# A change to a kernel

A Trainium2 kernel in raw Bass. Each change is traced through the code before it is run; then its result is given, and at the end why.

## The inputs

From the reference program:

~~~python
D_MODEL = 1024
BATCH = 1
SEQ = 256
DEPTH = 2
N_MIXERS = 2
POOL_WINDOWS = (2, 4, 8, 16)
N_POOL_GROUPS = len(POOL_WINDOWS)
POOL_GROUP_DIM = D_MODEL // N_POOL_GROUPS
HEAD_DIM = 64
N_HEADS = D_MODEL // HEAD_DIM
DIL_CONFIGS = ((128, 1), (512, 4), (2048, 16))
N_DIL_GROUPS = len(DIL_CONFIGS)
ATTN_WIDTH = N_HEADS * HEAD_DIM
QKV_WIDTH = N_DIL_GROUPS * 3 * ATTN_WIDTH
D_FF = 2816
MACARON_WEIGHT = 0.5
ALPHA = (2.0 * DEPTH) ** 0.25
BETA = (8.0 * DEPTH) ** -0.25
LN_EPS = 1e-5
MASK_VALUE = -1e30
CTX_LEN = 256
GRID_W = 64
EPS = 1e-6
N_MOD = 9
FNET_GROUPS = 4
FNET_GROUP_DIM = 128
FNET_DIM = FNET_GROUPS * FNET_GROUP_DIM
NA_HEADS = 8
NA_HEAD_DIM = 64
NA_DIM = NA_HEADS * NA_HEAD_DIM
NA_KH = 8
NA_KW = 16
AB_IN_DIM = FNET_DIM + 3 * NA_DIM
AB_OUT_DIM = FNET_DIM + NA_DIM
MLA_HEADS = 8
MLA_NOPE = 128
MLA_ROPE = 64
MLA_V = 128
MLA_Q_RANK = 384
MLA_KV_RANK = 128
MLA_IN_DIM = MLA_Q_RANK + MLA_KV_RANK + MLA_ROPE
ROPE_BASE = 10000.0
Q_BLOCK = 128
def setup_inputs(seed=0):
    out = dict(first_inputs(seed))
    for name, value in second_inputs(seed + 1).items():
        if name != "x":
            out[name + "_2"] = value
    return out
def setup_inputs(seed=0):
    import zlib
    import numpy as np
    out = dict(_drawn_inputs(seed))
    spreads = {}
    factors = {'norm_g_2': 8.0,
     'ab_rpb_2': 8.0,
     'mla_g_q_2': 8.0,
     'mla_g_kv_2': 24.094,
     'final_g_2': 7.884}
    for name, (base, spread) in spreads.items():
        noise = np.random.default_rng([zlib.crc32(name.encode()), seed]).standard_normal(out[name].shape)
        drawn = base * np.exp(spread * noise) if base else spread * noise
        out[name] = jnp.asarray(drawn.astype(out[name].dtype))
    for name, factor in factors.items():
        out[name] = (out[name] * factor).astype(out[name].dtype)
    return out
~~~

## The kernel

This version passes the check below. Parts that the changes do not touch are left out, as marked.

~~~python
from contextlib import ExitStack
import numpy as np
import concourse.bass as bass
from concourse import mybir
F32 = mybir.dt.float32
F32R = mybir.dt.float32r
ALU = mybir.AluOpType
ACT = mybir.ActivationFunctionType
AX_X = mybir.AxisListType.X
P = 128
S = 256
D = 1024
DC = D // P
F = 2816
FC = F // P
DEPTH = 2
# ... lines 17 to 22 left out
NA_HEADS = 8
# ... lines 24 to 27 left out
N_MOD = 9
MODC = N_MOD * DC
GRID_W = 64
GRID_H = S // GRID_W
RPB_H, RPB_W = 15, 31
UNIT = 2048
RAW_SLOTS = 4
SPLIT_SLOTS = 3
H_CHUNKS = 24
FAR = 1e32
class Engine:
    def __init__(self, sem):
        self.sem, self.count, self.queue, self.seen = sem, 0, [], {}
    def wait(self, *marks):
        for mark in marks:
            if isinstance(mark, list):
                self.wait(*mark)
            elif mark is not None and self.seen.get(mark[0].name, 0) < mark[1]:
                self.seen[mark[0].name] = mark[1]
                self.queue.append(lambda e, m=mark: e.wait_ge(m[0], m[1]))
    def run(self, op, *marks):
        self.wait(*marks)
        self.count += 1
        self.queue.append(lambda e: op(e).then_inc(self.sem, 1))
        return (self.sem, self.count)
    def quiet(self, op, *marks):
        self.wait(*marks)
        self.queue.append(op)
    def dma(self, out, in_, slot, *marks):
        self.wait(*marks)
        slot[1] += 16
        self.queue.append(lambda e: e.dma_start(out, in_).then_inc(slot[0], 16))
        return (slot[0], slot[1])
# ... lines 61 to 63 left out
def build_program(nc, a, out):
    with ExitStack() as ctx:
        place = [nc.sbuf_base + (-nc.sbuf_base) % 64]
        def at(name, shape, dtype, offset):
            return nc.alloc_sbuf_tensor_at(name, shape, dtype, offset=offset)
        def room(nbytes):
            here = place[0]
            place[0] += nbytes + (-nbytes) % 64
            assert place[0] <= nc.sbuf_usable_end, (place, nc.sbuf_usable_end)
            return here
        def sb(name, shape, dtype=F32):
            return at(name, shape, dtype, room(4 * int(np.prod(shape[1:]))))
        m = {}
        m["x"] = sb("x", [P, DC, 2 * S])
        m["in_hi"] = sb("in_hi", [P, DC, 2 * S], F32R)
        m["in_lo"] = sb("in_lo", [P, DC, 2 * S], F32R)
        base = room(4 * 2 * H_CHUNKS * S)
        m["h_hi"] = at("h_hi", [P, H_CHUNKS * S], F32R, base)
        m["h_lo"] = at("h_lo", [P, H_CHUNKS * S], F32R, base + 4 * H_CHUNKS * S)
        m["work"] = at("work", [P, 2 * H_CHUNKS * S], F32, base)
        m["raw"] = [sb(f"raw{i}", [P, UNIT]) for i in range(RAW_SLOTS)]
        m["hi"] = [sb(f"hi{i}", [P, UNIT], F32R) for i in range(SPLIT_SLOTS)]
        m["lo"] = [sb(f"lo{i}", [P, UNIT], F32R) for i in range(SPLIT_SLOTS)]
        base = room(4 * DC * 2 * S)
        m["tmp"] = at("tmp", [P, DC * 2 * S], F32, base)
        m["latent"] = at("latent", [P, 2560], F32R, base + 4 * 1536)
        m["const"] = sb("const", [P, 2048])
        m["ident"] = sb("ident", [P, P])
        m["mean_w"] = sb("mean_w", [P, P])
        m["stat"] = sb("stat", [P, 4, 2 * S])
# ... lines 94 to 104 stand in the diff
        for i in range(RAW_SLOTS):
            sems[f"raw{i}"] = ctx.enter_context(nc.semaphore(f"raw{i}_landed"))
        for n in ("consts", "rows", "tokens", "context", "table", "rpb", "bias", "out"):
            sems[n] = ctx.enter_context(nc.semaphore(f"{n}_landed"))
        plan = []
        Program(nc, a, out, m, sems, plan, True).emit()
        program = Program(nc, a, out, m, sems, plan, False)
# ... lines 112 to 116 left out
        block.vector(program.dve.play)
        block.tensor(program.pe.play)
class Program:
    def __init__(self, nc, a, out, m, sems, plan, dry):
        self.nc, self.a, self.out, self.m, self.plan, self.dry = nc, a, out, m, plan, dry
# ... lines 122 to 131 stand in the diff
        self.norm_added, self.norm_sum = {}, {}
        self.norming = None
        self.in_read = None
        self.h_read = None
# ... lines 136 to 179 stand in the diff
        assert self.bank_free[b] != "held"
        self.pe.wait(self.bank_free[b])
        self.bank_free[b] = "held"
        return b, self.m["banks"][b]
    def mm(self, out, lhs, rhs, start=True, stop=True, mark=False):
        op = lambda e: e.matmul(out, lhs, rhs, start=start, stop=stop)
        return self.pe.run(op) if mark else self.pe.quiet(op)
    def mm3(self, out, w, x, start, stop, mark=False):
        self.mm(out, w[0], x[0], start=start, stop=False)
        self.mm(out, w[0], x[1], start=False, stop=False)
        return self.mm(out, w[1], x[0], start=False, stop=stop, mark=mark)
    def transpose(self, out, in_, mark=False):
        n = in_.shape[0]
        op = lambda e: e.transpose(out, in_, self.m["ident"][0:n, 0:n])
        return self.pe.run(op) if mark else self.pe.quiet(op)
    def project(self, w_dram, n_out, x, N, evacuate, backwards=False):
        K = w_dram.shape[0] // P
        view = w_dram.rearrange("(k p) n -> p k n", p=P)
        width = min(2 * P, n_out)
        for c0 in sorted(range(0, n_out, width), reverse=backwards):
            if self.norming and N == 2 * S:
                unit, hi, lo = self.weights(view[:, :, c0:c0 + width], ahead=SPLIT_SLOTS - 1)
                taken = self.start_product(unit, hi, lo)
            else:
                unit, hi, lo = self.weights(view[:, :, c0:c0 + width])
                taken = self.product(unit, hi, lo, width, K, x, N, self.advance if self.norming else None)
            for i, (b, ps, mark) in enumerate(taken):
                evacuate(c0 // P + i, b, ps, mark)
        return mark
    def project_gated(self, w_dram, layer, slot):
        x, x0, x1 = (self.stage_in(t0, n) for t0, n in ((0, 2 * S), (0, S), (S, S)))
        view = w_dram.rearrange("(k p) n -> p k n", p=P)
        residual = self.add_gated(layer, slot, (0, 1))
        def add(d, b, ps, mark):
            self.bank_free[b] = residual(d, ps, mark)
        self.project(w_dram[:, 0:D - 2 * P], D - 2 * P, x, 2 * S, add)
        unit, hi, lo = self.weights(view[:, :, D - 2 * P:])
        for s in (0, 1):
            residual = self.add_gated(layer, slot, (s,))
            taken = self.open_banks(2 * P)
            marks = self.accumulate(hi, lo, taken, DC, (x0, x1)[s], 0, S,
                                    self.start_norm if s else None)
            self.in_read = marks[1]
            for j in (0, 1):
                self.bank_free[taken[j][2]] = residual(DC - 2 + j, taken[j][3], marks[j])
        self.used[unit] = marks[1]
        self.advance()
    def open_banks(self, width):
        return [(j, min(P, width - j)) + self.bank() for j in range(0, width, P)]
    def accumulate(self, hi, lo, taken, K, x, t0, n, midway=None):
        marks = []
        for k in range(K):
# ... lines 232 to 234 left out
            for j, w, b, ps in taken:
                mark = self.mm3(ps[0:w, t0:t0 + n], (hi[:, k, j:j + w], lo[:, k, j:j + w]), x_k,
                                k == 0, k == K - 1, mark=k == K - 1)
                if k == K - 1:
                    marks.append(mark)
        return marks
    def product(self, unit, hi, lo, width, K, x, N, midway=None):
        taken = self.open_banks(width)
        marks = self.accumulate(hi, lo, taken, K, x, 0, N, midway)
        self.used[unit] = marks[-1]
        return [(t[2], t[3], mark) for t, mark in zip(taken, marks)]
    def start_product(self, unit, hi, lo):
        taken = self.open_banks(2 * P)
        self.accumulate(hi, lo, taken, DC, self.stage_in(0, S), 0, S, self.advance)
        marks = self.accumulate(hi, lo, taken, DC, self.stage_in(S, S), S, S)
        self.used[unit] = marks[-1]
        return [(t[2], t[3], mark) for t, mark in zip(taken, marks)]
# ... lines 252 to 257 left out
    def stage_in(self, lo_t, n):
        hi, lo = self.m["in_hi"], self.m["in_lo"]
        streams = range(lo_t // S, (lo_t + n) // S)
        def chunk(k):
            ready = self.in_ready[k]
            self.pe.wait([ready[s] for s in streams] if isinstance(ready, dict) else ready)
            return hi[:, k, lo_t:lo_t + n], lo[:, k, lo_t:lo_t + n]
        return chunk
    def setup(self):
        m, a, act, dve, pe, sync, pool = self.m, self.a, self.act, self.dve, self.pe, self.sync, self.pool
        tok = m["tmp"][:, :].rearrange("p (s t d) -> p s t d", s=2, t=2)
# ... lines 269 to 274 stand in the diff
            [(0, "norm_g_2", 48), (48, "pool_scale", 8), (56, "final_g_2", 8), (64, "mla_g_q_2", 3),
             (67, "mla_g_kv_2", 1), (68, "c_2", 8), (76, "c_ctx_2", 8)],
            [(0, "ada_b_2.0", 72)],
            [(0, "ada_b_2.1", 72)],
        ]
        n_rows, landed = [], None
        for g, parts in enumerate(plan):
            for r0, name, n in parts:
                src = a[name]
                landed = act.dma(rows[r0:r0 + n, g * P:(g + 1) * P], src, self.slot["rows"])
            n_rows.append(r0 + n)
        self.context_landed = act.dma(tok[:, 1, :, :], a["ctx_2"].rearrange("b (t p) d -> p (b t) d", p=P),
                                      self.slot["context"])
        self.const_tables = act.dma(m["const"][:, :], a["k_block1"], self.slot["table"])
        pe.wait(consts)
        self.transpose_in(tok[:, 0], x_in, 0)
        pe.wait(landed)
        self.col = {}
        b, ps = self.bank()
        for g, n in enumerate(n_rows):
            mark = self.transpose(ps[:, g * P:g * P + n], rows[0:n, g * P:(g + 1) * P], mark=g == 3)
            for r0, name, k in plan[g]:
                self.col[name] = g * P + r0
        read = act.run(lambda e: e.activation(m["cols"][:, 0:96], ps[:, 0:96], ACT.Copy), mark)
        read = act.run(lambda e: e.activation(m["cols"][:, 128:212], ps[:, 128:212], ACT.Copy))
        for g in (2, 3):
            read = act.run(lambda e, g=g: e.activation(
                m["cols"][:, g * P:g * P + 72], ps[:, g * P:g * P + 72], ACT.Copy))
        self.bank_free[b] = read
# ... lines 304 to 321 stand in the diff
        for d in range(DC):
            b, ps = self.bank()
            for t in range(2):
                mark = self.transpose(ps[:, t * P:(t + 1) * P], tok[:, t, d * P:(d + 1) * P], mark=t == 1)
            x = m["x"][:, d, t0:t0 + S]
            done = self.dve.run(lambda e, x=x, ps=ps: e.tensor_copy(x, ps[:, 0:S]), mark)
            self.bank_free[b] = self.x_ready[stream * DC + d] = done
            if stream == 0:
                self.in_ready.append(self.split_act(d, t0, x, done))
        self.tmp_read = self.tmp_read + [mark]
    def split_act(self, d, t0, x, mark, n=S):
# ... lines 333 to 385 stand in the diff
        gate, up = (w.rearrange("(k p) n -> p k n", p=P) for w in (w_gate, w_up))
        down = w_down.rearrange("(f p) n -> p f n", p=P)
        h_hi, h_lo = (m[k][:, :].rearrange("p (f t) -> p f t", t=N) for k in ("h_hi", "h_lo"))
        room = H_CHUNKS * S // N
# ... lines 390 to 392 left out
        for first, last in groups:
            h_ready = {}
            for f0 in range(first, last, 2):
                products = start(gate[:, :, 0:2 * P], up[:, :, 0:2 * P]) if start and f0 == 0 else []
                for w in (gate, up)[len(products):]:
                    if self.norming:
                        unit, hi, lo = self.weights(w[:, :, 0:2 * P], ahead=SPLIT_SLOTS - 1)
                        products.append(self.start_product(unit, hi, lo))
# ... lines 401 to 408 stand in the diff
                    (bg, g, g_mark), (bu, u, u_mark) = products[0][f - f0], products[1][f - f0]
                    s = gates[:, f % 2, 0:N]
                    h32 = gates[:, 2 + f % 2, 0:N]
                    dh, dl = h_hi[:, f - first, :], h_lo[:, f - first, :]
                    slot_read = split_h[-2:-1] if len(split_h) > 1 else self.stat_read
                    silu = act.run(lambda e, s=s, g=g: e.activation(s, g[:, 0:N], ACT.Silu), g_mark,
                                   slot_read)
                    self.bank_free[bg] = silu
                    prod = dve.run(lambda e, s=s, u=u, o=h32: e.scalar_tensor_tensor(
                        o, s, 0.5, u[:, 0:N], ALU.mult, ALU.mult), silu, u_mark, slot_read)
                    self.bank_free[bu] = prod
                    hi_w = act.run(lambda e, o=dh, i=h32: e.activation(o, i, ACT.Copy), prod, self.h_read)
                    lo_w = dve.run(lambda e, o=dl, i=h32, h=dh: e.tensor_tensor(
# ... lines 422 to 429 stand in the diff
            if last == FC:
                act.quiet(lambda e: e.preload_act_table_set("natural_log_exp_and_others"))
            if before_down:
                before_down()
            parts = [(f, min(f + 8, last)) for f in range(first, last, 8)]
            by_stream = DC - 2 if N == 2 * S and last == FC else DC
            for d0 in range(0, by_stream, 2):
                taken = [self.bank(), self.bank()]
                for f0, f1 in parts:
                    unit, hi, lo = self.weights(down[:, f0:f1, d0 * P:d0 * P + 2 * P])
                    for d in range(2):
                        for f in range(f0, f1):
                            pe.wait(*h_ready[f])
                            mark = self.mm3(taken[d][1][:, 0:N],
                                            (hi[:, f - f0, d * P:d * P + P], lo[:, f - f0, d * P:d * P + P]),
                                            (h_hi[:, f - first, :], h_lo[:, f - first, :]),
                                            f == first, f == last - 1, mark=f == f1 - 1)
                        if f1 == last:
# ... lines 448 to 453 stand in the diff
                         for i, (f0, f1) in enumerate(parts)]
                for s in (0, 1):
                    taken = [self.bank(), self.bank()]
                    for (f0, f1), (unit, hi, lo) in zip(parts, units):
                        for d in range(2):
                            for f in range(f0, f1):
                                mark = self.mm3(
                                    taken[d][1][:, 0:S],
                                    (hi[:, f - f0, d * P:d * P + P], lo[:, f - f0, d * P:d * P + P]),
                                    [h[:, f - first, s * S:s * S + S] for h in (h_hi, h_lo)],
                                    f == first, f == last - 1, mark=f == f1 - 1)
                            if f1 == last:
                                b, ps = taken[d]
                                self.bank_free[b] = residual(by_stream + d, ps, mark, True, (s,))
                        if s == 1:
                            self.used[unit] = mark
                            if f0 == parts[0][0]:
# ... lines 471 to 473 left out
    def add_scaled(self, t0):
        def residual(d, ps, mark, last=True):
            x = self.m["x"][:, d, t0:t0 + S]
            done = self.dve.run(lambda e: e.scalar_tensor_tensor(
                x, x, ALPHA, ps[:, 0:S], ALU.mult, ALU.add), mark, self.x_ready[d])
            self.x_ready[d] = done
            self.feed_norm(d)
            return done
        return residual
    def add_gated(self, layer, slot, streams):
        def residual(d, ps, mark, last=True, part=streams):
            for s in part:
                x = self.m["x"][:, d, s * S:s * S + S]
                gate = self.m["mod"][:, layer, slot * DC + d, s:s + 1]
                p = ps[:, (s - part[0]) * S:(s - part[0] + 1) * S]
                done = self.dve.run(lambda e, x=x, g=gate, p=p: e.scalar_tensor_tensor(
                    x, p, g, x, ALU.mult, ALU.add), mark, self.x_ready[s * DC + d], self.mod_ready[layer])
                self.x_ready[s * DC + d] = done
            if last:
                self.feed_norm(d, part)
            return done
        return residual
    def norm_of(self, kind, streams=(0,), norming=None):
        self.norm = (kind, streams, norming)
    def feed_norm(self, d, streams=(0,)):
        m, act, dve = self.m, self.act, self.dve
        kind, all_streams, _ = self.norm
        t0, N = streams[0] * S, S * len(streams)
# ... lines 502 to 504 left out
        added_before = [self.norm_added.get(s) for s in streams]
        if kind == "rms":
            total = tmp[:, 0, t0:t0 + N]
            free = [self.tmp_read, self.norm_chunk_read.get(d)]
            added = act.run(lambda e: e.activation(tmp[:, d, t0:t0 + N], x[:, d, :], ACT.Square), ready, free)
            if d:
                added = dve.run(lambda e: e.tensor_tensor(total, total, tmp[:, d, t0:t0 + N], ALU.add), added,
                                added_before)
        elif d:
            total = tmp[:, 0, S:2 * S]
            first = x[:, 0, :] if d == 1 else total
            added = dve.run(lambda e: e.tensor_tensor(total, first, x[:, d, :], ALU.add), ready,
# ... lines 517 to 523 left out
    def mean_of(self, stream, total):
        b, ps = self.bank()
        self.pe.wait(self.norm_added[stream], self.mean_ready)
        mark = self.mm(ps[:, 0:S], self.m["mean_w"][:, :], total, mark=True)
        self.norm_sum[stream] = (b, ps, mark)
        self.norm_chunk_read = {}
    def inv_root(self, b, ps, N, mark, factor, eps, silu_next=False, t0=0, meanwhile=None):
# ... lines 531 to 534 left out
        self.bank_free[b] = var
# ... lines 536 to 544 left out
    def layer_norm(self, index, permuted=False, split=True, meanwhile=None):
# ... lines 546 to 549 left out
        b, ps, mark = self.norm_sum[0]
        b2, ps2 = self.bank()
        step = 2
        for r0 in range(0, DC, step):
            r = slice(r0, r0 + step)
            mean = ps[:, 0:S][:, None, :].broadcast_to([P, step, S])
# ... lines 556 to 558 left out
            pe.wait(sq)
# ... lines 560 to 562 left out
        self.bank_free[b] = sub
# ... lines 564 to 569 left out
        for d in range(DC):
            gain = m["cols"][:, self.col["ln_gain"] + index * DC + d:][:, 0:1]
            bias = m["cols"][:, self.col["ln_bias"] + index * DC + d:][:, 0:1]
# ... lines 573 to 635 left out
    def rms_both(self, layer, i, shift, scale):
# ... lines 637 to 641 left out
        b, ps, mark0 = self.norm_sum[0]
# ... lines 643 to 649 left out
        b, ps, mark1 = self.norm_sum[1]
# ... lines 651 to 653 left out
        done = self.rms_chunks(layer, shift, 1, range(DC), ready, root1, mark1)
        self.stat_read = self.tmp_read = [done]
    def rms_mod(self, layer, i, shift, scale, s=0, silu_next=True):
        gained = self.rms_gain(layer, i, scale)
        b, ps, mark = self.norm_sum[s]
# ... lines 659 to 661 left out
        done = self.rms_chunks(layer, shift, s, range(DC), self.in_ready, root, mark, gained)
        self.stat_read = self.tmp_read = [done]
    def pool_mixer(self):
# ... lines 665 to 668 left out
        mean = m["work"][:, 0:0 + 2 * S]
# ... lines 670 to 681 left out
        for g in reversed(range(4)):
            stat = m["stat"][:, g % 2, :].rearrange("p (d t) -> p d t", d=2)
            src, half = padded[:, 2 * g:2 * g + 2, :], 1
            n = W
            step = zero
            for i in range(g + 1):
                n -= half
                dst = sums[:, i % 2, :, 0:n]
                step = dve.run(lambda e, d=dst, s=src, n=n, h=half: e.tensor_tensor(
                    d, s[:, :, 0:n], s[:, :, h:h + n], ALU.add), step, u_ready[2 * g + 1])
                src, half = sums[:, i % 2], half * 2
# ... lines 693 to 695 left out
            step = dve.run(lambda e, s=src, f=first, inv=inv, o=stat: e.tensor_tensor(
                o, s[:, :, f:f + S], inv, ALU.mult), step, self.const_tables, prev[g % 2])
            step = dve.run(lambda e, u=u, o=stat: e.tensor_tensor(o, o, u, ALU.subtract), step)
# ... lines 699 to 705 left out
        view = a["pool_w_group"][0].rearrange("g (c p) e -> p (g c) e", p=P)
        unit, whi, wlo = self.weights(view)
        y_ready = {}
        for e_ in reversed(range(DC)):
            g, j = e_ // 2, (e_ % 2) * P
            pe.wait(mixed_ready[g])
# ... lines 712 to 725 left out
        self.used[unit] = mark
        self.stat_read = [y_ready[0]]
        residual = self.add_scaled(0)
        def add(d, b, ps, mark):
            self.bank_free[b] = residual(d, ps, mark)
        def y(k):
            pe.wait(y_ready[k])
            return h_hi[:, DC + k, :], h_lo[:, DC + k, :]
        self.h_read = self.project(a["pool_w_out"][0], D, y, S, add)
    def attend(self, items):
# ... lines 736 to 739 left out
        for step in range(n_items + 2):
# ... lines 741 to 761 left out
            if 1 <= step <= n_items:
# ... lines 763 to 767 left out
                pe.wait(s["exp"])
# ... lines 769 to 775 left out
            if step >= 2:
# ... lines 777 to 781 left out
                pe.wait(s["back"], it.get("ready"))
# ... lines 783 to 791 left out
    def turn_rows(self, rows, n_tiles, chunk0, n_chunks, ready):
        m, act, dve, pe = self.m, self.act, self.dve, self.pe
        N = n_tiles * P
        pe.wait(ready)
        marks = []
# ... lines 797 to 813 left out
        view = w_dram.rearrange("(k p) n -> p k n", p=P)
        width = min(UNIT // K, 512, n)
        done = []
# ... lines 817 to 833 left out
    def dilated_mixer(self):
# ... lines 835 to 844 left out
        for hq in range(HEADS // 4):
# ... lines 846 to 865 left out
            pe.wait(*ready)
# ... lines 867 to 892 left out
        residual = self.add_scaled(0)
# ... lines 894 to 908 left out
        src = self.a["ab_rpb_2"][0].rearrange("h r c -> (h r) c")
# ... lines 910 to 916 left out
    def na_bias_loads(self):
        bias = self.m["work"][:, 8192:8192 + 4096].rearrange("p (h t n) -> p h t n", h=NA_HEADS, t=2)
        self.na_bias, scratch, free = bias, self.a["scratch"], self.h_read
        self.sync.wait(self.rpb_stored)
        for h in range(NA_HEADS):
            for qr in range(GRID_H):
                row = h * RPB_H + RPB_H // 2 - qr
                src = bass.AP(scratch.tensor, row * GRID_W * P + GRID_W - 1,
                              [[P - 1, GRID_W], [GRID_W * P, GRID_H], [1, GRID_W]])
                p0 = (qr % 2) * GRID_W
                dst = bias[p0:p0 + GRID_W, h, qr // 2, :].rearrange("p (r c) -> p r c", r=GRID_H)
# ... lines 928 to 930 left out
    def mask_na_bias(self):
        m, bias = self.m, self.na_bias
# ... lines 933 to 936 left out
    def fourier_na_mixer(self, layer):
        m, act, dve, pe, a = self.m, self.act, self.dve, self.pe, self.a
        w_in = a["ab_w_in_2"][0]
        N = 2 * S
# ... lines 941 to 945 left out
        def keeper(name, dst, factor=1.0):
# ... lines 947 to 955 left out
        pe.wait(ready["u"], self.const_tables)
# ... lines 957 to 964 left out
        for c0, name, dst, factor in ((512, "q", qT, HEAD ** -0.5), (1024, "k", kT, 1.0)):
# ... lines 966 to 970 left out
        pe.wait(spec_ready)
# ... lines 972 to 986 left out
        pe.wait(ready["q"], ready["k"], v_done)
        items = []
        for t in range(4):
            for h in range(NA_HEADS):
# ... lines 991 to 995 left out
                def bias(o, ps, marks, h=h, t=t):
# ... lines 997 to 1003 left out
        done, summed = self.attend(items)
# ... lines 1005 to 1008 left out
    def mla_mixer(self, layer):
        m, act, dve, pe, a = self.m, self.act, self.dve, self.pe, self.a
        N = 2 * S
# ... lines 1012 to 1045 left out
        pe.wait(ready["kr"], tables)
# ... lines 1047 to 1051 left out
        self.bank_free[b2] = r0
        r1 = dve.run(lambda e: e.tensor_copy(kr[:, S:N], both[:, S:N]), m1, m2)
        r2 = dve.run(lambda e: e.tensor_tensor(kr[:, 0:S], both[:, 0:S], cos, ALU.mult))
        self.bank_free[b1] = r2
        kr_done = dve.run(lambda e: e.tensor_tensor(kr[:, 0:S], kr[:, 0:S], spare[:, 0:S], ALU.add), r0, r2)
        sq = m["tmp"][:, 1536:2560]
        def latent_norm(chunks, n, width, gain, his, los, marks):
            b, ps = self.bank()
            for d, c in enumerate(chunks):
                q = work[:, 7680 + d * n:7680 + (d + 1) * n]
                s = act.run(lambda e, q=q, c=c: e.activation(q, c, ACT.Square), marks[d], h_free)
                pe.wait(s)
# ... lines 1064 to 1075 left out
        kv_ready, mark = latent_norm([ckv], N, P, self.col["mla_g_kv_2"], [ckv_hi], [ckv_lo], [ready["kv"]])
        h_free = [h_free, mark]
        q_ready, mark = latent_norm([cq[:, c, :] for c in range(3)], S, Q_RANK, self.col["mla_g_q_2"],
                                    [cq_hi[:, c, :] for c in range(3)], [cq_lo[:, c, :] for c in range(3)],
                                    [ready[c] for c in range(3)])
        self.h_read = [h_free, mark]
        w_uq = a["mla_w_uq_2"][0].rearrange("(k p) n -> p k n", p=P)
        pe.wait(q_ready)
        for j in range(MLA_HEADS // 2):
            cols = w_uq[:, :, j * 384:(j + 1) * 384]
            heads = [cols[:, k, :].rearrange("p (h c) -> p h c", h=2) for k in range(3)]
            unit, hi, lo = self.weights(cols, [(k * 384 + first, heads[k][:, :, c0:c1]) for k in range(3)
                                               for first, c0, c1 in ((0, 0, NOPE), (2 * NOPE, NOPE, 192))])
            for part in range(3):
# ... lines 1090 to 1098 left out
                else:
                    raw = spare[:, 0:S]
                    c1 = act.run(lambda e, ps=ps: e.activation(raw, ps[:, 0:S], ACT.Copy), mark, kr_done)
                    self.bank_free[b] = c1
                    pe.wait(c1)
# ... lines 1104 to 1108 left out
                    d2 = dve.run(lambda e, o=o: e.tensor_tensor(o, raw, cos, ALU.mult), c1)
                    kr_done = dve.run(lambda e, o=o, t=t: e.tensor_tensor(o, o, t, ALU.add), d1, d2)
            self.used[unit] = mark
        unit, hi, lo = self.weights(a["mla_w_uk_2"][0].rearrange("(k p) n -> p k n", p=P))
        pe.wait(kv_ready)
        for h in range(MLA_HEADS):
            b, ps = self.bank()
            w = [t[:, 0, h * P:(h + 1) * P] for t in (hi, lo)]
            mark = self.mm3(ps[:, 0:N], w, (ckv_hi, ckv_lo), True, True, mark=True)
            kn_done = act.run(lambda e, ps=ps, h=h: e.activation(kn[:, h, :], ps[:, 0:N], ACT.Copy), mark)
            self.bank_free[b] = kn_done
        self.used[unit] = mark
        v_done, mark = self.value_rows(a["mla_w_uv_2"][0], lambda k: (ckv_hi, ckv_lo), 4,
                                       lambda t: v[:, t, :])
        self.tmp_read = [mark, kv_ready, q_ready]
        rows = m["tmp"][:, 0:2048].rearrange("p (t n) -> p t n", t=2)
        pe.wait(q_done, kn_done, v_done, kr_done)
        items = []
        for t in range(2):
            for h in range(MLA_HEADS):
                r = (h % 2) * ROPE
                def scores(ps, h=h, r=r, t=t):
                    self.mm(ps[:, 0:N], qn[:, h, t * P:(t + 1) * P], kn[:, h, :], True, False)
                    return self.mm(ps[:, 0:N], qr[r:r + ROPE, h // 2, t * P:(t + 1) * P],
                                   kr[r:r + ROPE, :], False, True, mark=True)
                items.append(dict(
                    n=N, scores=scores, bias=None, scale=float((NOPE + ROPE) ** -0.5), width=P,
                    values=[v[:, k, h * P:(h + 1) * P] for k in range(4)],
                    o=rows[:, t, h * P:(h + 1) * P]))
        done, summed = self.attend(items)
        self.h_read = summed
        turned = self.turn_rows(lambda t: rows[:, t, :], 2, 0, DC, done)
        residual = self.add_gated(layer, 5, (0,))
        def add(d, b, ps, mark):
            self.bank_free[b] = residual(d, ps, mark)
        self.in_ready = turned
        self.in_read = self.project(a["mla_w_o_2"][0], D, self.stage_in(0, S), S, add)
    def finish(self):
        m, dve, act, pe = self.m, self.dve, self.act, self.pe
        b, ps, mark = self.norm_sum[0]
# ... lines 1149 to 1152 left out
        for d in range(DC):
            x, g = m["x"][:, d, 0:S], m["cols"][:, g0 + d:g0 + d + 1]
            n = dve.run(lambda e, x=x, g=g: e.scalar_tensor_tensor(x, x, g, y, ALU.mult, ALU.mult), root)
            pe.wait(n)
            b, ps = self.bank()
# ... lines 1158 to 1160 left out
            done = act.run(lambda e, o=o, ps=ps: e.activation(
                o, ps[:, 0:S].rearrange("p (t n) -> p t n", t=2), ACT.Copy), mark, self.h_read)
            self.bank_free[b] = done
        self.sync.wait(self.sync.dma(out, rows, self.slot["out"], done))
    def emit(self):
        a = self.a
        self.setup()
        both = (0, 1)
        for i in range(DEPTH):
            w = [a[f"ffn1_w_{k}"][i] for k in ("gate", "up", "down")]
            extra = None
            if i == 0:
# ... lines 1173 to 1179 stand in the diff
            else:
                self.dilated_mixer()
# ... lines 1182 to 1191 stand in the diff
            self.norm_of("rms", both, self.rms_both(layer, 1, 3, 4))
            self.ffn(*w, 2 * S, self.add_gated(layer, 2, both),
                     start=self.first_products if layer == 0 else None)
            if last:
                self.norm_of("rms")
# ... lines 1197 to 1201 left out
                self.fourier_na_mixer(layer)
                self.const_read = [self.h_read, self.dve_mark()]
                self.norm_of("rms", both, self.rms_both(layer + 1, 0, 0, 1))
            streams = (0,) if last else both
            w = [a[f"ffn_w_{k}_2"][layer, 1] for k in ("gate", "up", "down")]
# ... lines 1207 to 1215 stand in the diff
        self.rms_mod(0, 0, 0, 1, s=1, silu_next=False)
        self.norm = norm
    def first_products(self, gate, up):
        norm = self.norm
        latents, context = self.stage_in(0, S), self.stage_in(S, S)
        units, banks, products = [], [], []
        def context_product(w, ahead):
            units.append(self.weights(w, ahead=ahead))
            banks.append(self.open_banks(2 * P))
            self.accumulate(*units[-1][1:], banks[-1], DC, context, S, S)
        context_product(gate, 2)
        self.load_mixer_tables()
        self.norm_of("rms")
        self.layer_norm(DEPTH * 3 - 1, split=False, meanwhile=lambda: context_product(up, 1))
        self.rms_mod(0, 0, 0, 1)
        self.split_until(self.taken + 1)
        for (unit, hi, lo), taken in zip(units, banks):
            marks = self.accumulate(hi, lo, taken, DC, latents, 0, S)
            self.used[unit] = marks[-1]
            self.split_until(self.taken + 1 + len(products))
            products.append([(t[2], t[3], mark) for t, mark in zip(taken, marks)])
# ... lines 1237 to 1240 left out
def tables():
# ... lines 1242 to 1244 left out
    for w in (2, 4, 8, 16):
        lo, hi = np.clip(t - w // 2, 0, S), np.clip(t + w // 2, 0, S)
        inverse.append(1.0 / (hi - lo))
# ... lines 1248 to 1254 left out
    for i in range(2):
        r = slice(i * P, (i + 1) * P)
        tiles.append(np.concatenate([d0[r], d1[r, r], d2[r, r]], axis=1))
# ... lines 1258 to 1269 left out
    row, colf = (t // GRID_W).astype(f32), (t % GRID_W).astype(f32)
    ar, ac = row[:, None] * inv[None], colf[:, None] * inv[None]
# ... lines 1272 to 1293 left out
def build(nc, shapes):
# ... lines 1295 to 1297 left out
    a["scratch"] = nc.dram_tensor("rpb_rows", (NA_HEADS * RPB_H, GRID_W, P), F32, kind="Internal").ap()
# ... lines 1299 to 1301 left out
    for layer in range(DEPTH):
# ... lines 1303 to 1315 left out
~~~

## The check

Each version is built for the chip and then run in the instruction-level simulator with its race detector on. The run must end, and the outputs must be finite and agree with the reference within bounds. A version can fail by a data race, a semaphore race, a deadlock, NaN or inf, wrong values, a read of memory that it has not written, or a refusal by the build. The simulator fills memory that was never written with NaN and refuses most reads of bytes that still belong to an earlier tile.

## Change 1, to the kernel above

~~~diff
--- before.py
+++ after.py
@@ -94,11 +94,11 @@
         m["cols"] = sb("cols", [P, 512])
         m["mod"] = sb("mod", [P, DEPTH, MODC, 2])
         m["gain"] = sb("gain", [P, DC, 2])
-        m["c_split"] = sb("c_split", [P, DC, 4], F32R)
         m["c_silu"] = sb("c_silu", [P, DC, 2])
         m["soft"] = sb("soft", [P, 4, 4])
         m["rpb"] = sb("rpb", [NA_HEADS * RPB_H, P])
-        m["ada_row"] = sb("ada_row", [4, 512])
+        m["ada_acc"] = sb("ada_acc", [P, 2, 512])
+        m["ones"] = sb("ones", [P, 1])
         m["banks"] = [ctx.enter_context(nc.psum_tensor(f"bank{i}", [P, 512], F32)) for i in range(8)]
         names = "pe act dve pool sync".split()
         sems = {n: ctx.enter_context(nc.semaphore(f"{n}_done")) for n in names}
@@ -122,10 +122,13 @@
         self.pe, self.act, self.dve, self.pool, self.sync = (
             Engine(sems[n]) for n in ("pe", "act", "dve", "pool", "sync"))
         self.slot = {n: [sems[n], 0] for n in sems}
-        self.loaded = self.split = self.taken = 0
-        self.raw_landed, self.hi_done, self.lo_done, self.used = {}, {}, {}, {}
+        self.loaded = self.at = self.split = self.taken = 0
+        self.raw_landed, self.raw_read, self.hi_done, self.lo_done, self.used = {}, {}, {}, {}, {}
         self.next_bank, self.bank_free = 0, [None] * 8
-        self.ada_blocks, self.ada_pending = [], None
+        self.ada_halves = [(layer, n, half) for layer in range(DEPTH) for n in range(N_MOD * D // 512)
+                           for half in range(2)]
+        self.ada_period, self.ada_ticks = 3, 0
+        self.ada_done, self.ada_summed, self.mod_ready = {}, None, [None] * DEPTH
         self.x_ready = [None] * (2 * DC)
         self.in_ready = []
         self.norm, self.norm_chunk_read = None, {}
@@ -136,44 +139,46 @@
         self.tmp_read = []
         self.stat_read = []
     def load_unit(self, i):
-        parts, A, B = self.plan[i]
-        before = i - RAW_SLOTS
-        marks = [self.hi_done[before], self.lo_done[before]] if before >= 0 else []
+        parts = self.plan[i][0]
         for first, src in parts:
             n = src.shape[1] * src.shape[2]
             dst = self.m["raw"][i % RAW_SLOTS][:, first:first + n].rearrange("p (a b) -> p a b", b=src.shape[2])
-            self.raw_landed[i] = self.sync.dma(dst, src, self.slot[f"raw{i % RAW_SLOTS}"], *marks)
-    def split_unit(self, i):
-        _, A, B = self.plan[i]
-        n, s = A * B, i % SPLIT_SLOTS
+            self.raw_landed[i] = self.sync.dma(dst, src, self.slot[f"raw{i % RAW_SLOTS}"],
+                                               self.raw_read.get(i - RAW_SLOTS))
+    def split_unit(self, i, j):
+        n, s = self.plan[i][1] * self.plan[i][2], j % SPLIT_SLOTS
         raw, hi, lo = self.m["raw"][i % RAW_SLOTS], self.m["hi"][s], self.m["lo"][s]
-        before = self.used[i - SPLIT_SLOTS] if i >= SPLIT_SLOTS else None
-        self.hi_done[i] = self.act.run(
+        before = self.used[j - SPLIT_SLOTS] if j >= SPLIT_SLOTS else None
+        self.hi_done[j] = self.act.run(
             lambda e: e.activation(hi[:, 0:n], raw[:, 0:n], ACT.Copy), self.raw_landed[i], before)
-        self.lo_done[i] = self.dve.run(
+        self.lo_done[j] = self.dve.run(
             lambda e: e.tensor_tensor(lo[:, 0:n], raw[:, 0:n], hi[:, 0:n].bitcast(F32), ALU.subtract),
-            self.raw_landed[i], self.hi_done[i], before)
+            self.raw_landed[i], self.hi_done[j], before)
+        self.raw_read[i] = [self.hi_done[j], self.lo_done[j]]
+    def split_until(self, end):
+        while not self.dry and self.split < end and self.at < len(self.plan):
+            while self.loaded < min(self.at + RAW_SLOTS, len(self.plan)):
+                self.load_unit(self.loaded)
+                self.loaded += 1
+            if self.plan[self.at][3]:
+                self.ada_products(self.at, *self.plan[self.at][3])
+            else:
+                self.split_unit(self.at, self.split)
+                self.split += 1
+            self.at += 1
     def weights(self, src, parts=None, ahead=SPLIT_SLOTS):
         A, B = src.shape[1], src.shape[2]
         assert A * B <= UNIT and src.shape[0] == P
-        i = self.taken
+        j = self.taken
         self.taken += 1
         if self.dry:
-            self.plan.append((parts or [(0, src)], A, B))
+            self.plan.append((parts or [(0, src)], A, B, None))
         else:
-            assert self.plan[i][1:] == (A, B)
-            self.split_until(i + ahead)
-            self.pe.wait(self.hi_done[i], self.lo_done[i])
-        s = i % SPLIT_SLOTS
+            self.split_until(j + ahead)
+            self.pe.wait(self.hi_done[j], self.lo_done[j])
+        s = j % SPLIT_SLOTS
         hi, lo = (self.m[k][s][:, 0:A * B].rearrange("p (a b) -> p a b", a=A) for k in ("hi", "lo"))
-        return i, hi, lo
-    def split_until(self, end):
-        while not self.dry and self.split < min(end, len(self.plan)):
-            while self.loaded < min(self.split + RAW_SLOTS, len(self.plan)):
-                self.load_unit(self.loaded)
-                self.loaded += 1
-            self.split_unit(self.split)
-            self.split += 1
+        return j, hi, lo
     def bank(self):
         b = self.next_bank
         self.next_bank = (b + 1) % 8
@@ -269,6 +274,7 @@
         consts = sync.dma(m["ident"][:, :], a["k_ident"], self.slot["consts"])
         x_in = sync.dma(tok[:, 0, :, :], a["x"].rearrange("b (t p) d -> p (b t) d", p=P), self.slot["tokens"])
         mean = dve.run(lambda e: e.memset(m["mean_w"][:, :], 1.0 / D))
+        mean = dve.run(lambda e: e.memset(m["ones"][:, :], 1.0))
         rows = m["work"]
         plan = [
             [(0, "ln_gain", 48), (48, "ln_bias", 48)],
@@ -304,18 +310,10 @@
         self.cols_ready = read
         c0 = self.col["c_2"]
         c_view = m["cols"][:, c0:c0 + 16].rearrange("p (v d) -> p d v", v=2)
-        silu = act.run(lambda e: e.activation(m["c_silu"][:, :, :], c_view, ACT.Silu), read)
-        hi = act.run(lambda e: e.activation(m["c_split"][:, :, 0:2], m["c_silu"][:, :, :], ACT.Copy), silu)
-        self.c_ready = dve.run(lambda e: e.tensor_tensor(
-            m["c_split"][:, :, 2:4], m["c_silu"][:, :, :], m["c_split"][:, :, 0:2].bitcast(F32),
-            ALU.subtract), hi)
+        self.c_ready = act.run(lambda e: e.activation(m["c_silu"][:, :, :], c_view, ACT.Silu), read)
         self.load_rpb()
         self.mean_ready = mean
         self.h_read = mark
-        self.ada_blocks = [(layer, n) for layer in range(DEPTH) for n in range(N_MOD * D // 512)]
-        self.ada_bank = None
-        self.ada_free = None
-        self.mod_ready = [None] * DEPTH
     def transpose_in(self, tok, landed, stream):
         m, t0 = self.m, stream * S
         self.pe.wait(landed)
@@ -333,53 +331,47 @@
         hi, lo = (self.m[k][:, d, t0:t0 + n] for k in ("in_hi", "in_lo"))
         h = self.act.run(lambda e: e.activation(hi, x, ACT.Copy), mark, self.in_read)
         return self.dve.run(lambda e: e.tensor_tensor(lo, x, hi.bitcast(F32), ALU.subtract), h)
-    def ada_step(self):
-        m, pe, act, dve = self.m, self.pe, self.act, self.dve
-        if self.ada_bank is None:
-            if not self.ada_blocks:
-                return
-            self.ada_at, self.ada_bank = self.ada_blocks.pop(0), self.bank()
-            half = 0
-        else:
-            half = 1
-        (layer, n), (b, ps) = self.ada_at, self.ada_bank
-        view = self.a["ada_w_2"][layer].rearrange("(k p) n -> p k n", p=P)
-        pe.wait(self.c_ready)
-        unit, hi, lo = self.weights(view[:, 4 * half:4 * half + 4, 512 * n:512 * n + 512])
+    def ada_tick(self):
+        self.ada_ticks += 1
+        if not self.ada_halves or self.ada_ticks % self.ada_period:
+            return
+        layer, n, half = self.ada_halves.pop(0)
+        if self.dry:
+            view = self.a["ada_w_2"][layer].rearrange("(k p) n -> p k n", p=P)
+            src = view[:, 4 * half:4 * half + 4, 512 * n:512 * n + 512]
+            self.plan.append(([(0, src)], 4, 512, (layer, n, half)))
+        if half:
+            self.ada_sum(layer, n)
+    def ada_products(self, i, layer, n, half):
+        m, acc = self.m, self.m["ada_acc"]
+        raw = m["raw"][i % RAW_SLOTS][:, :].rearrange("p (k n) -> p k n", k=4)
+        added = {c: self.ada_done.get((layer, n, 0)) for c in range(2)}
         for k in range(4):
-            c = m["c_split"][:, 4 * half + k, :]
-            last = half == 1 and k == 3
-            self.mm(ps[0:4, :], c, hi[:, k, :], start=half == 0 and k == 0, stop=False)
-            mark = self.mm(ps[0:4, :], c, lo[:, k, :], start=False, stop=last, mark=k == 3)
-        self.used[unit] = mark
-        if half == 0:
-            return
-        self.ada_bank = None
-        self.finish_ada()
-        row = m["ada_row"]
-        copied = act.run(lambda e: e.activation(row[:, :], ps[0:4, :], ACT.Copy), mark, self.ada_free)
-        self.bank_free[b] = copied
-        self.ada_pending = (layer, n, row, copied)
-    def finish_ada(self):
-        if self.ada_pending is None:
-            return
-        m, dve = self.m, self.dve
-        layer, n, row, copied = self.ada_pending
-        self.ada_pending = None
-        self.pe.wait(copied)
+            for c in range(2):
+                o, w, factor = acc[:, c, :], raw[:, k, :], m["c_silu"][:, 4 * half + k, c:c + 1]
+                if half == k == 0:
+                    op = lambda e, o=o, w=w, f=factor: e.tensor_scalar(o, w, f, None, ALU.mult)
+                else:
+                    op = lambda e, o=o, w=w, f=factor: e.scalar_tensor_tensor(o, w, f, o, ALU.mult, ALU.add)
+                mark = added[c] = self.dve.run(op, self.raw_landed[i], self.c_ready, self.ada_summed,
+                                               added.get(c))
+        self.raw_read[i] = self.ada_done[layer, n, half] = mark
+    def ada_sum(self, layer, n):
+        m, acc = self.m, self.m["ada_acc"]
+        self.pe.wait(self.ada_done.get((layer, n, 1)), self.mean_ready)
         b, ps = self.bank()
         for j in range(4):
-            mark = self.transpose(ps[:, 4 * j:4 * j + 4], row[:, j * P:(j + 1) * P], mark=j == 3)
-        self.ada_free = mark
-        v = ps[:, 0:16].rearrange("p (j c) -> p j c", c=4)
-        mod = m["mod"][:, layer, 4 * n:4 * n + 4, :]
+            for c in range(2):
+                mark = self.mm(ps[:, 2 * j + c:2 * j + c + 1], acc[:, c, j * P:(j + 1) * P],
+                               m["ones"][:, 0:1], mark=j == 3 and c == 1)
+        self.ada_summed = mark
         bias = self.col[f"ada_b_2.{layer}"] + 4 * n
         bias = m["cols"][:, bias:bias + 4][:, :, None].broadcast_to([P, 4, 2])
-        one = dve.run(lambda e: e.tensor_tensor(mod, v[:, :, 0:2], bias, ALU.add), mark, self.cols_ready)
-        two = dve.run(lambda e: e.tensor_tensor(mod, v[:, :, 2:4], mod, ALU.add), one)
-        self.bank_free[b] = two
-        self.mod_ready[layer] = two
-    def ffn(self, w_gate, w_up, w_down, N, residual, ada=False, extra=None, before_down=None,
+        done = self.dve.run(lambda e: e.tensor_tensor(
+            m["mod"][:, layer, 4 * n:4 * n + 4, :], ps[:, 0:8].rearrange("p (j c) -> p j c", c=2), bias,
+            ALU.add), mark, self.cols_ready)
+        self.bank_free[b] = self.mod_ready[layer] = done
+    def ffn(self, w_gate, w_up, w_down, N, residual, extra=None, before_down=None,
             start=None):
         m, act, dve, pe = self.m, self.act, self.dve, self.pe
         x = self.stage_in(0, N)
@@ -401,8 +393,7 @@
                         continue
                     unit, hi, lo = self.weights(w[:, :, f0 * P:f0 * P + 2 * P])
                     products.append(self.product(unit, hi, lo, 2 * P, DC, x, N))
-                    if ada and w is gate:
-                        self.ada_step()
+                    self.ada_tick()
                 mark = products[1][1][2]
                 self.in_read = mark
                 for f in (f0, f0 + 1):
@@ -422,8 +413,6 @@
                         o, i, h.bitcast(F32), ALU.subtract), hi_w, self.h_read)
                     split_h.append(lo_w)
                     h_ready[f] = [hi_w, lo_w]
-                if ada:
-                    self.ada_step()
                 if extra and f0 == 4:
                     extra()
             self.stat_read = split_h[-1:]
@@ -448,6 +437,7 @@
                             b, ps = taken[d]
                             self.bank_free[b] = residual(d0 + d, ps, mark, last == FC)
                     self.used[unit] = mark
+                    self.ada_tick()
             if by_stream < DC:
                 parts = [(first, last - 7), (last - 7, last)]
                 units = [self.weights(down[:, f0:f1, by_stream * P:], ahead=SPLIT_SLOTS - i)
@@ -1173,7 +1163,7 @@
                 tok = self.m["tmp"][:, 2048:4096].rearrange("p (t d) -> p t d", t=2)
                 extra = lambda: self.transpose_in(tok, self.context_landed, 1)
             self.norm_of("ln")
-            self.ffn(*w, S, self.add_scaled(0), ada=True, extra=extra)
+            self.ffn(*w, S, self.add_scaled(0), extra=extra)
             self.layer_norm(i * 3, permuted=i == 1)
             if i == 0:
                 self.pool_mixer()
@@ -1182,10 +1172,11 @@
                 self.const_read = self.dve_mark()
             self.layer_norm(i * 3 + 1)
             w = [a[f"ffn2_w_{k}"][i] for k in ("gate", "up", "down")]
-            self.ffn(*w, S, self.add_scaled(0), ada=True,
+            self.ffn(*w, S, self.add_scaled(0),
                      before_down=self.first_context_norm if i == DEPTH - 1 else None)
             if i < DEPTH - 1:
                 self.layer_norm(i * 3 + 2)
+        self.ada_period = 2
         for layer in range(DEPTH):
             last = layer == DEPTH - 1
             w = [a[f"ffn_w_{k}_2"][layer, 0] for k in ("gate", "up", "down")]
@@ -1207,9 +1198,7 @@
             self.ffn(*w, S * len(streams), self.add_gated(layer, 8, streams))
         self.finish()
     def first_context_norm(self):
-        while self.ada_blocks or self.ada_bank:
-            self.ada_step()
-        self.finish_ada()
+        assert self.ada_halves[0][0] == 1
         norm, self.norm = self.norm, ("rms", (1,), None)
         for d in range(DC):
             self.feed_norm(d, (1,))
~~~

### Trace

1. The hunks, in order.
   - Buffers: `c_split` and `ada_row` go. `ada_acc` [P,2,512] and `ones` [P,1] arrive.
   - State: `at` indexes the plan and `split`/`taken` count split units. `raw_read`, `ada_halves`, `ada_period`, `ada_done` and `ada_summed` are added.
   - Loader: `load_unit` waits on `raw_read`. `split_unit(i, j)` uses raw slot i%4 and hi/lo slot j%3. `split_until` sends tagged entries to `ada_products`.
   - Setup: memset of `ones`; `c_ready` becomes the ACT Silu mark.
   - Modulation: DVE products from raw into `ada_acc`, then PE sums against `ones`, one bank, one DVE add into `mod`.
   - `ffn`: a tick after each ordinary gate/up unit and each ordinary down unit.
   - `emit`: period 3, then 2. `first_context_norm` asserts instead of draining.

2. Space, in bytes per partition. x, in_hi and in_lo take 49152; work 49152; raw 32768; hi and lo 49152; tmp 16384; const 8192; ident and mean_w 1024; stat 8192. That is 214016. Adding cols 2048, mod 1152, gain 64, c_split 128, c_silu 64, soft 64, rpb 512 and ada_row 2048 gives 220096 before. After: minus 128 and 2048, plus 4096 and 64, is 222080. The old total already exceeds the 208 KiB (212992) that the Trainium skill's SBUF page gives after the descriptor scratch, so `sbuf_usable_end` here is above that figure. Against the 229376 active bytes, 7296 remain, less `sbuf_base`. The exact limit is not printed, so a small risk stays.

3. Raw slot reuse. Could unit i overwrite raw before its reader ends? Loading runs to `at + 3`, which needs `raw_read[at - 1]`. Entry `at - 1` has been handled, so that key exists. For i=4 the wait is `raw_read[0]`, both split marks. If entry 3 is modulation, the load of 7 waits on its last DVE mark. That mark's count covers the seven earlier products. Each product also waited on `raw_landed[i]`, so the earlier DMA has landed in full before the next increments that semaphore. Closed by `self.raw_read[i] = self.ada_done[layer, n, half] = mark`.

4. Hi/lo slots. Unit j waits on `used[j - 3]`. An ordinary `weights(j)` splits through j+2 and needs `used[j-1]`, which the previous product stored. In `first_products`, with gate g: ahead 2 covers g and g+1, which `weights(g-1)` has already split; ahead 1 adds nothing; `split_until(self.taken + 1)` splits g+2, needing `used[g-1]`. The two final down units use ahead 3 and 2, again reaching only j+2. No missing key. Modulation entries no longer take a hi/lo slot at all.

5. Is `ada_done` present when `ada_sum` runs, given that `.get` would hide an absence? The tick follows `weights(T-1)` with ahead 3, so units through T+1 are split. The entry lies between units T-1 and T in the plan, so `at` has passed it. Norming units with ahead 2 reach `continue` and do not tick. The PE wait is real.

6. Could products for n+1 overwrite `ada_acc` before the sum of n has been issued?
   - Period 3: the next entry follows unit T+2 and splitting stopped after T+1.
   - Period 2: the next entry follows unit T+1. The loop ends when `self.split < end` fails, with `at` pointing at that entry. It runs in the next `weights`, after `ada_sum` set `ada_summed`.
   
   Period 2 is exact, with no margin, but it holds. Units without ticks only widen the gap, and no printed call makes `split` exceed T+2.

7. The accumulator chain. Half 0, k=0 uses `tensor_scalar`; the rest use `scalar_tensor_tensor` with `o` as input and output. The Trainium skill's VectorE page warns that DRAIN does not make same-engine read-after-write safe. Each op waits on `added.get(c)`, and half 1 starts from `ada_done` of half 0, so every read has its semaphore. All operands are SBUF fp32 starting at partition 0 and the scalar is [P,1].

8. The period change. A macaron ffn has 22 gate/up units. If its 22 chunks form one group (`room` is 24; the grouping line is left out), down has 4 × 3 = 12 units, so 34 ticks. Four give 136 ticks. Entries fall at 3, ..., 135: 45 halves. The 36 halves of layer 0 end at tick 108. `first_context_norm` comes at 102 + 22 = 124, with 41 popped, so the assert sees layer 1 and `mod[0]` is complete. Next entry: 138, since 137 is odd. Entry 45 (counted from 0) is a half 1 and follows 44 at 135, so there is no collision.

9. Is layer 1 ready in time? The remaining 27 halves fall on ticks 138 to 190, needing 54. Layer 0's first ffn gives 20 gate/up ticks (two units come from `start`), plus down 8 + 6 if there are two groups of two parts: 34, tick 170. The second supplies the other 20 during gate/up and the first down group, before its final down units feed `rms_both(layer + 1, 0, 0, 1)`. Even with two norming units missing ticks, 20 gate/up plus 8 down ticks precede them. The grouping lines are left out, but there is slack of at least eight ticks.

10. The sum itself. `lhsT` is [128,128] and `rhs` is [128,1], so the output is [128,1] at column 2j+c: the sum over partitions for modulation column j*128+m. The view `(j c)` matches `mod[..., 4n+j, c]`. Eight matmuls with start=True share a bank. By the Trainium skill's PSUM page, `first_mm` clears bits and not data, so finished columns stay. The DVE add waits for the eighth mark and has only one PSUM input. PE needs `ones`: `mean_ready` is now the second memset's mark, and its count covers `mean_w` too.

11. Banks. At a gate tick two banks are held and the sum takes a third; up then takes two more, within eight. Down holds two across three parts with at most one sum. Bank reuse waits on `bank_free`, and the sum's bank is freed by `done`.

12. Deadlock and removed waits. Every wait names a mark already emitted, so queues filled in emission order cannot form a cycle. The removed PE wait on `c_ready` belonged to reads of `c_split`, which are gone. The new reader of `c_silu` is DVE, and it waits on `c_ready`. The first modulation entry follows three ordinary units, after setup. Dry and real passes pop the same halves at the same ticks, so the plan indices agree.

13. Values. The 1024-term sums are now fp32 products with an fp32 cross-partition matmul, with no hi/lo split needed. Nothing there loosens accuracy noticeably.

14. Weighing: no certain fault was found. What remains is the unprinted space limit, the hidden group lines and hidden uses of `mod`. The riskiest access is the half-0 overwrite of `ada_acc` at period 2, closed by `while not self.dry and self.split < end` stopping before the entry and by the wait on `self.ada_summed`. The forecast is a pass.

Verdict before the run: it passes the check (chance of passing: 88 in 100).

### Result

The version passed the check.

## Why change 1 passed

A near version failed with a data race:

~~~text
RaceCondition: Single-core race (core 0)
READ(ada_acc_77) without proper synchronization with prior op WRITE(ada_acc_77) which is DVE instruction #23, but this READ is only synchronized with DVE instructions through #19.
Prior Instruction I-4318 : DVE TensorScalarPtr wait:S[raw3_landed]>=16 out=[dt.float32@ada_acc_77_set:[[1024, 128], [1, 512]]] in=[dt.float32@raw3_58_set:[[2048, 128], [1, 512]], dt.float32@c_silu_74_set:[[16, 128], [1, 1]]] op0=AluOpType.mult reverse0=False op1=AluOpType.bypass reverse1=False apply_transpose=False is_tensor_scalar_addr=False is_scalar_tensor_tensor=False is_tensor_tensor_scan=False negate_second_output=False  update:S[dve_done]++1
[cut]
~~~

From that version to this one:

~~~diff
--- before.py
+++ after.py
@@ -346,4 +346,5 @@
         m, acc = self.m, self.m["ada_acc"]
         raw = m["raw"][i % RAW_SLOTS][:, :].rearrange("p (k n) -> p k n", k=4)
+        added = {c: self.ada_done.get((layer, n, 0)) for c in range(2)}
         for k in range(4):
             for c in range(2):
@@ -353,5 +354,6 @@
                 else:
                     op = lambda e, o=o, w=w, f=factor: e.scalar_tensor_tensor(o, w, f, o, ALU.mult, ALU.add)
-                mark = self.dve.run(op, self.raw_landed[i], self.c_ready, self.ada_summed)
+                mark = added[c] = self.dve.run(op, self.raw_landed[i], self.c_ready, self.ada_summed,
+                                               added.get(c))
         self.raw_read[i] = self.ada_done[layer, n, half] = mark
     def ada_sum(self, layer, n):
~~~

The easiest place to break is the running sum in `ada_products`. Each `scalar_tensor_tensor(o, w, f, o, ALU.mult, ALU.add)` reads the half of `ada_acc` that an earlier DVE instruction wrote, two products back. The near version waited only on `self.raw_landed[i], self.c_ready, self.ada_summed`, and none of these names the previous product.

Its run reported a READ of `ada_acc` that needed DVE instruction #23 but was synchronized only through #19. The prior op, I-4318, is a `TensorScalarPtr` multiply waiting on `raw3_landed`. That fits the `half == k == 0` product of plan entry 3. The reader is not named; it is likely the k=1 product on the same half.

This version stores each product's mark in `added[c]` and passes `added.get(c)` to the next. It seeds the chain from `self.ada_done.get((layer, n, 0))`, so half 1 also waits for half 0.

The deciding rule is that order on the DVE queue does not make a same-engine read-after-write safe. The message shows the checker enforcing it. The Trainium skill's VectorE page states the same, though the stale cases it measured have other shapes. The overwrite by the next block is covered separately by `self.ada_summed`.

On a chip. No chip run of this version is shown, and a pass in the simulator leaves that open.

The trace in hindsight. The forecast was right. Step 7 decided it: it named the accumulator chain, the skill's warning, `added.get(c)` and the seed from half 0. That is exactly what the near version lacked. The recount gives 222080 bytes, 34 ticks per macaron ffn, 41 halves popped at tick 124 and 45 by tick 136, with the last at tick 190. Step 2 left the exact space limit open, and steps 8 and 9 rested on the left-out grouping lines. The pass settles that the buffers fit, that the assert holds, and that the outputs, which depend on the modulation values, agree with the reference within the bounds. The exact slack in step 9 stays unprinted.

To carry over. When a sum moves from PSUM accumulation to a chain of VectorE instructions on one SBUF buffer, check that each product waits on the mark of the product whose output it reads, or on a later mark whose count covers it, including across the two halves of a block.
